# Rescheduling of the adaptive-modulation weight steps across the attention units in stage_mix: one step per unit, with a new order of the four parts

A Trainium2 kernel in raw Bass, reviewed for correctness before it was run.

## The reference

~~~python
import math
import jax
import jax.numpy as jnp
from jax import lax
import numpy as np
D_MODEL = 1024
BATCH = 1
SEQ = 1024
DEPTH = 1
HEAD_DIM = 64
HEADS_PER_GROUP = 4
DILATION_GROUPS = ((128, 1), (512, 4), (2048, 16))
N_GROUPS = len(DILATION_GROUPS)
ATTN_WIDTH = N_GROUPS * HEADS_PER_GROUP * HEAD_DIM
ATTN_OUT = HEADS_PER_GROUP * HEAD_DIM
ROPE_THETA = 500000.0
ROPE_DIM = HEAD_DIM // 4
NEG_BIG = -1e30
HYENA_WIDTH = D_MODEL // 2
HYENA_ORDER = 2
HYENA_EMB = 33
HYENA_BANDS = (HYENA_EMB - 1) // 2
HYENA_FILTER_HIDDEN = 64
HYENA_SHORT = 3
HYENA_DECAY_SHORT_PCT = 0.3
HYENA_DECAY_LONG_PCT = 1.5
HYENA_DECAY_TARGET = 1e-2
HYENA_FILTER_INIT = 0.05
PEER_HEADS = 8
PEER_NKEYS = 128
PEER_EXPERTS = PEER_NKEYS * PEER_NKEYS
PEER_KEY_DIM = 128
PEER_TOPK = 16
PEER_CHUNK = 128
N_BRANCH = 2
IN_WIDTH = (HYENA_ORDER + 1) * HYENA_WIDTH + 3 * ATTN_WIDTH + N_BRANCH * D_MODEL
DN_ALPHA = (2.0 * DEPTH) ** 0.25
DN_BETA = (8.0 * DEPTH) ** -0.25
ADA_INIT = 0.2
LN_EPS = 1e-5
kernel_name = 'hybrid_hyena_dilated_attn_peer_encoder'
def layer_norm(x, g, b):
    xf = x.astype(jnp.float32)
    mu = jnp.mean(xf, axis=-1, keepdims=True)
    var = jnp.mean(jnp.square(xf - mu), axis=-1, keepdims=True)
    y = (xf - mu) * lax.rsqrt(var + LN_EPS) * g.astype(jnp.float32) + b.astype(jnp.float32)
    return y.astype(x.dtype)
def short_conv(z, w, b):
    zp = jnp.pad(z, ((0, 0), (1, 1), (0, 0)))
    return zp[:, :-2] * w[0] + zp[:, 1:-1] * w[1] + zp[:, 2:] * w[2] + b
def hyena_filters(L, f1_w, f1_b, f1_freq, f2_w, f2_b, f2_freq, f3_w):
    f32 = jnp.float32
    t = jnp.linspace(0.0, 1.0, L, dtype=f32)[:, None]
    w = 2.0 * math.pi * jnp.arange(L, dtype=f32)[:, None] / L
    f = jnp.linspace(1e-4, HYENA_BANDS - 1, HYENA_BANDS, dtype=f32)[None, :]
    z = jnp.concatenate([t, jnp.cos(f * w), -jnp.sin(f * w)], axis=-1)
    h = jnp.sin(f1_freq.astype(f32) * (z @ f1_w.astype(f32) + f1_b.astype(f32)))
    h = jnp.sin(f2_freq.astype(f32) * (h @ f2_w.astype(f32) + f2_b.astype(f32)))
    h = (h @ f3_w.astype(f32)).reshape(L, 2, HYENA_ORDER, HYENA_WIDTH)
    max_decay = math.log(HYENA_DECAY_TARGET) / HYENA_DECAY_SHORT_PCT
    min_decay = math.log(HYENA_DECAY_TARGET) / HYENA_DECAY_LONG_PCT
    deltas = jnp.linspace(min_decay, max_decay, HYENA_WIDTH, dtype=f32)
    decay = jnp.exp(-t * jnp.abs(deltas)[None, :])
    h = h * decay[:, None, None, :]
    fwd, bwd = h[:, 0], h[:, 1]
    k2 = jnp.concatenate([fwd, jnp.zeros((1, HYENA_ORDER, HYENA_WIDTH), f32), bwd[:0:-1]], axis=0)
    return jnp.fft.rfft(k2, axis=0)
def long_conv(z, kf, bias):
    L = z.shape[1]
    zf = jnp.fft.rfft(z.astype(jnp.float32), n=2 * L, axis=1)
    y = jnp.fft.irfft(zf * kf[None], n=2 * L, axis=1)[:, :L]
    return (y + z.astype(jnp.float32) * bias.astype(jnp.float32)).astype(z.dtype)
def hyena_mixer(p_h, conv_w, conv_b, f1_w, f1_b, f1_freq, f2_w, f2_b, f2_freq, f3_w, bias):
    zc = short_conv(p_h, conv_w, conv_b)
    v, x1, x2 = jnp.split(zc, 3, axis=-1)
    K = hyena_filters(p_h.shape[1], f1_w, f1_b, f1_freq, f2_w, f2_b, f2_freq, f3_w)
    z = v
    for o, gate in enumerate((x1, x2)):
        z = gate * long_conv(z, K[:, o], bias[o])
    return z
def rotary(t, positions):
    f32 = jnp.float32
    inv = ROPE_THETA ** (-jnp.arange(0, ROPE_DIM, 2, dtype=f32) / ROPE_DIM)
    ang = positions.astype(f32)[..., None] * inv
    cos = jnp.cos(ang)[:, :, None, :]
    sin = jnp.sin(ang)[:, :, None, :]
    half = ROPE_DIM // 2
    t1 = t[..., :half].astype(f32)
    t2 = t[..., half:ROPE_DIM].astype(f32)
    out = jnp.concatenate([t1 * cos - t2 * sin, t2 * cos + t1 * sin, t[..., ROPE_DIM:].astype(f32)], axis=-1)
    return out.astype(t.dtype)
def dilated_window_attention(q, k, v, dilation, half):
    B, S, H, E = q.shape
    n = S // dilation
    blk = half
    nb = -(-n // blk)
    n_pad = nb * blk
    f32 = jnp.float32
    def to_blocks(t):
        t = t.reshape(B, n, dilation, H, E).transpose(0, 2, 1, 3, 4)
        t = jnp.pad(t, ((0, 0), (0, 0), (0, n_pad - n), (0, 0), (0, 0)))
        return t.reshape(B, dilation, nb, blk, H, E)
    def windows(t):
        tp = jnp.pad(t, ((0, 0), (0, 0), (1, 1), (0, 0), (0, 0), (0, 0)))
        return jnp.concatenate([tp[:, :, :-2], tp[:, :, 1:-1], tp[:, :, 2:]], axis=3)
    def from_blocks(t):
        t = t.reshape((B, dilation, n_pad) + t.shape[4:])[:, :, :n]
        t = jnp.swapaxes(t, 1, 2)
        return t.reshape((B, S) + t.shape[3:])
    qb = to_blocks(q).astype(f32) * (E ** -0.5)
    kw = windows(to_blocks(k)).astype(f32)
    vw = windows(to_blocks(v)).astype(f32)
    s = jnp.einsum('brnqhe,brnkhe->brnhqk', qb, kw)
    qi = jnp.arange(nb)[:, None] * blk + jnp.arange(blk)[None, :]
    kj = (jnp.arange(nb)[:, None] - 1) * blk + jnp.arange(3 * blk)[None, :]
    mask = (jnp.abs(qi[:, :, None] - kj[:, None, :]) <= half) & (kj[:, None, :] >= 0) & (kj[:, None, :] < n)
    mask = mask[None, None, :, None]
    s = jnp.where(mask, s, NEG_BIG)
    m = jnp.max(s, axis=-1)
    p = jnp.where(mask, jnp.exp(s - m[..., None]), 0.0)
    l = jnp.sum(p, axis=-1)
    acc = jnp.einsum('brnhqk,brnkhe->brnqhe', p, vw)
    acc = from_blocks(acc)
    m = from_blocks(jnp.swapaxes(m, 3, 4))
    l = from_blocks(jnp.swapaxes(l, 3, 4))
    return acc, m, l
def attention_mixer(qkv, positions):
    B, S, _ = qkv.shape
    qkv = qkv.reshape(B, S, 3, N_GROUPS * HEADS_PER_GROUP, HEAD_DIM)
    q = rotary(qkv[:, :, 0], positions)
    k = rotary(qkv[:, :, 1], positions)
    v = qkv[:, :, 2]
    accs, ms, ls = [], [], []
    for g, (window, dilation) in enumerate(DILATION_GROUPS):
        hs = slice(g * HEADS_PER_GROUP, (g + 1) * HEADS_PER_GROUP)
        a, m, l = dilated_window_attention(q[:, :, hs], k[:, :, hs], v[:, :, hs], dilation, window // (2 * dilation))
        accs.append(a)
        ms.append(m)
        ls.append(l)
    ms = jnp.stack(ms)
    wts = jnp.exp(ms - jnp.max(ms, axis=0, keepdims=True))
    num = jnp.sum(wts[..., None] * jnp.stack(accs), axis=0)
    den = jnp.sum(wts * jnp.stack(ls), axis=0)
    out = num / den[..., None]
    return out.reshape(B, S, ATTN_OUT).astype(qkv.dtype)
def peer(u, wq, keys, utab, vtab):
    B, S, D = u.shape
    T = B * S
    xt = u.reshape(T, D)
    q = (xt @ wq).reshape(T, PEER_HEADS, 2, PEER_KEY_DIM)
    s = jnp.einsum('thpe,hpke->thpk', q.astype(jnp.float32), keys.astype(jnp.float32))
    sv, si = lax.top_k(s, PEER_TOPK)
    cand = (sv[:, :, 0, :, None] + sv[:, :, 1, None, :]).reshape(T, PEER_HEADS, PEER_TOPK * PEER_TOPK)
    cidx = (si[:, :, 0, :, None] * PEER_NKEYS + si[:, :, 1, None, :]).reshape(T, PEER_HEADS, PEER_TOPK * PEER_TOPK)
    tv, ti = lax.top_k(cand, PEER_TOPK)
    eidx = jnp.take_along_axis(cidx, ti, axis=-1)
    g = jax.nn.softmax(tv, axis=-1)
    nc = T // PEER_CHUNK
    eidx = eidx.reshape(nc, PEER_CHUNK, PEER_HEADS * PEER_TOPK)
    g = g.reshape(nc, PEER_CHUNK, PEER_HEADS * PEER_TOPK)
    xc = xt.reshape(nc, PEER_CHUNK, D)
    def chunk(args):
        xb, ib, gb = args
        a = jnp.einsum('cd,ced->ce', xb, utab[ib]).astype(jnp.float32)
        coef = (gb * jax.nn.gelu(a, approximate=False)).astype(xb.dtype)
        return jnp.einsum('ce,ced->cd', coef, vtab[ib])
    return lax.map(chunk, (xc, eidx, g)).reshape(B, S, D)
def setup_inputs(seed: int = 0) -> dict:
    key = jax.random.key(seed)
    ks = jax.random.split(key, 32)
    f32 = jnp.float32
    def nrm(k, shape, scale):
        return jax.random.normal(k, shape, f32) * scale
    L, D, HW, HFH = DEPTH, D_MODEL, HYENA_WIDTH, HYENA_FILTER_HIDDEN
    return {
        'x': nrm(ks[0], (BATCH, SEQ, D), 1.0),
        'c': nrm(ks[1], (BATCH, D), 1.0),
        'positions': jnp.broadcast_to(jnp.arange(SEQ, dtype=jnp.int32)[None, :], (BATCH, SEQ)),
        'w_ada': nrm(ks[2], (L, D, 6 * D), ADA_INIT * D ** -0.5),
        'b_ada': nrm(ks[3], (L, 6 * D), 0.02),
        'w_in': nrm(ks[4], (L, D, IN_WIDTH), D ** -0.5),
        'hy_conv_w': nrm(ks[5], (L, HYENA_SHORT, 3 * HW), HYENA_SHORT ** -0.5),
        'hy_conv_b': nrm(ks[6], (L, 3 * HW), 0.02),
        'hy_f1_w': nrm(ks[7], (L, HYENA_EMB, HFH), HYENA_EMB ** -0.5),
        'hy_f1_b': nrm(ks[8], (L, HFH), 0.1),
        'hy_f1_freq': 1.0 + nrm(ks[9], (L, HFH), 0.01),
        'hy_f2_w': nrm(ks[10], (L, HFH, HFH), HFH ** -0.5),
        'hy_f2_b': nrm(ks[11], (L, HFH), 0.1),
        'hy_f2_freq': 1.0 + nrm(ks[12], (L, HFH), 0.01),
        'hy_f3_w': nrm(ks[13], (L, HFH, 2 * HYENA_ORDER * HW), HYENA_FILTER_INIT * HFH ** -0.5),
        'hy_bias': nrm(ks[14], (L, HYENA_ORDER, HW), 1.0),
        'w_branch_hyena': nrm(ks[15], (L, HW, D), HW ** -0.5),
        'w_branch_attn': nrm(ks[16], (L, ATTN_OUT, D), ATTN_OUT ** -0.5),
        'w_out': nrm(ks[17], (L, D, D), DN_BETA * D ** -0.5),
        'ln1_g': 1.0 + nrm(ks[18], (L, D), 0.01),
        'ln1_b': nrm(ks[19], (L, D), 0.01),
        'peer_wq': nrm(ks[20], (L, D, PEER_HEADS * 2 * PEER_KEY_DIM), D ** -0.5),
        'peer_keys': nrm(ks[21], (L, PEER_HEADS, 2, PEER_NKEYS, PEER_KEY_DIM), PEER_KEY_DIM ** -0.5),
        'peer_u': nrm(ks[22], (L, PEER_EXPERTS, D), D ** -0.5),
        'peer_v': nrm(ks[23], (L, PEER_EXPERTS, D), DN_BETA),
        'ln2_g': 1.0 + nrm(ks[24], (L, D), 0.01),
        'ln2_b': nrm(ks[25], (L, D), 0.01),
    }
def reference(x, c, positions, w_ada, b_ada, w_in, hy_conv_w, hy_conv_b, hy_f1_w, hy_f1_b, hy_f1_freq,
              hy_f2_w, hy_f2_b, hy_f2_freq, hy_f3_w, hy_bias, w_branch_hyena, w_branch_attn, w_out,
              ln1_g, ln1_b, peer_wq, peer_keys, peer_u, peer_v, ln2_g, ln2_b):
    hy_cols = (HYENA_ORDER + 1) * HYENA_WIDTH
    attn_cols = 3 * ATTN_WIDTH
    for l in range(DEPTH):
        ada = jax.nn.silu(c) @ w_ada[l] + b_ada[l]
        sh1, sc1, g1, sh2, sc2, g2 = jnp.split(ada[:, None, :], 6, axis=-1)
        u = x * (1.0 + sc1) + sh1
        proj = u @ w_in[l]
        p_h, p_qkv, p_gate = jnp.split(proj, [hy_cols, hy_cols + attn_cols], axis=-1)
        y_h = hyena_mixer(p_h, hy_conv_w[l], hy_conv_b[l], hy_f1_w[l], hy_f1_b[l], hy_f1_freq[l],
                          hy_f2_w[l], hy_f2_b[l], hy_f2_freq[l], hy_f3_w[l], hy_bias[l])
        y_a = attention_mixer(p_qkv, positions)
        gate_h, gate_a = jnp.split(jax.nn.sigmoid(p_gate), 2, axis=-1)
        merged = gate_h * (y_h @ w_branch_hyena[l]) + gate_a * (y_a @ w_branch_attn[l])
        x = layer_norm(DN_ALPHA * x + (1.0 + g1) * (merged @ w_out[l]), ln1_g[l], ln1_b[l])
        u2 = x * (1.0 + sc2) + sh2
        f = peer(u2, peer_wq[l], peer_keys[l], peer_u[l], peer_v[l])
        x = layer_norm(DN_ALPHA * x + (1.0 + g2) * f, ln2_g[l], ln2_b[l])
    return x
_drawn_inputs = setup_inputs
def setup_inputs(seed=0):
    import zlib
    import numpy as np
    out = dict(_drawn_inputs(seed))
    spreads = {}
    factors = {'hy_f1_freq': 7.466, 'hy_f2_freq': 7.204, 'ln2_g': 5.715, 'ln2_b': 5.61}
    for name, (base, spread) in spreads.items():
        noise = np.random.default_rng([zlib.crc32(name.encode()), seed]).standard_normal(out[name].shape)
        drawn = base * np.exp(spread * noise) if base else spread * noise
        out[name] = jnp.asarray(drawn.astype(out[name].dtype))
    for name, factor in factors.items():
        out[name] = (out[name] * factor).astype(out[name].dtype)
    return out
~~~

## The kernel before

This version passed the check below.

Parts that the change does not touch are left out, as marked.

~~~python
import math
from contextlib import ExitStack
import numpy as np
import concourse.bass as bass
from concourse import mybir
F32 = mybir.dt.float32
F32R = mybir.dt.float32r
F16 = mybir.dt.float16
I32 = mybir.dt.int32
U32 = mybir.dt.uint32
ALU = mybir.AluOpType
ACT = mybir.ActivationFunctionType
AX = mybir.AxisListType.X
P = 128
SEQ = 1024
D = 1024
KT = D // P
HALF = 512
HW = 512
HEADS = 12
HD = 64
SLOTS = 4
ROPE = 8
PH = 8
NK = 128
TOPK = 16
ALPHA = 2.0 ** 0.25
EPS = 1e-5
NEG = -1e30
CM_TILES = (3 * HW + 2 * D) // P
HY_TILES = 3 * HW // P
QKV = 3 * HEADS * HD
QC = 384
MAGIC = 1.5 * 2.0 ** 23
TWO_PI = (6.28125, 0.0019340515136718750, 1.2556659146443102e-06)
class Chain:
    def __init__(self, eng, sem):
        self.eng, self.sem, self.base, self.n = eng, sem, 0, 0
    def link(self, ins, K=None):
        self.n += 1
        ins.then_inc(self.sem, 1)
        if K is None:
            self.eng.wait_ge(self.sem, self.base + self.n)
        else:
            hold(self.eng, K, self.sem, self.base + self.n)
    def loop(self, i, per):
# ... lines 47 to 58 left out
def cleared_sems(nc, ctx, prefix):
# ... lines 60 to 63 left out
    def sem(name):
        used.append(nc.alloc_semaphore(name=prefix + name))
# ... lines 66 to 72 left out
def wrap(nc, chain, x, turns):
# ... lines 74 to 76 left out
    for part in TWO_PI:
        chain.link(v.scalar_tensor_tensor(out=x, in0=turns, scalar=-part, in1=x, op0=ALU.mult, op1=ALU.add))
    chain.link(v.tensor_scalar(x, x, -3.1415925, 3.1415925, ALU.max, ALU.min))
ADA_BUFS = 2
def stage_setup(nc, S, K, T):
    ctx = ExitStack()
    with ctx:
        sb = lambda n, s, d=F32: ctx.enter_context(nc.sbuf_tensor("su_" + n, s, d))
# ... lines 85 to 96 left out
        ps = ctx.enter_context(nc.psum_tensor("su_ps", [P, 2, HALF], F32))
# ... lines 98 to 182 left out
def stage_spectra(nc, S, K, T):
    ctx = ExitStack()
    with ctx:
        sb = lambda n, s, d=F32: ctx.enter_context(nc.sbuf_tensor("sp_" + n, s, d))
        sem = cleared_sems(nc, ctx, "sp_")
        FT = KT // 2
# ... lines 189 to 196 left out
        ps = ctx.enter_context(nc.psum_tensor("sp_ps", [P, 8, HALF], F32))
# ... lines 198 to 203 left out
        UNITS = 2 * FT
        STEPS = KT
        TAP_STEPS = ((0, 0), (0, 0), (0, 1), (1, 2))
        UNIT_STEPS = (((2, 3), (3, 4)), ((4, 5), (5, 6)), ((6, 7), (7, 8)))
# ... lines 208 to 215 left out
        def _(pool):
# ... lines 217 to 220 left out
            for o in range(2):
# ... lines 222 to 224 left out
                for lt in range(0, KT, 2):
                    n = o * KT + lt
                    pool.wait_ge(hi_ok, n + 1)
                    nc.gpsimd.tensor_tensor(taps_l[:, :, lt, :], pm[:, lt % 2, :, :], taps_h[:, :, lt, :].bitcast(F32),
                                            ALU.subtract).then_inc(lo_pool, 1)
            for n in range(6, UNITS):
                load_tab(n)
        @block.tensor
        def _(pe):
# ... lines 234 to 240 left out
            for o in range(2):
                for lt in range(KT):
# ... lines 243 to 245 left out
                    if o == 1 and lt < 2:
                        pe.wait_ge(ada_out, 2)
                    half, win = divmod(lt % FT, 2)
                    rows = slice(64 * half, 64 * half + 64)
                    cols = slice(2 * P * win + lt // FT, 2 * P * (win + 1), 2)
# ... lines 251 to 254 left out
                for q in range(FT):
# ... lines 256 to 259 left out
                    for j in range(2):
                        if n and j == 1:
                            pe.wait_ge(spec_ok, 2 * (n - 1) + 2)
                        for b in range(2):
                            for i in range(FT):
                                lt = b * FT + i
                                if q == 0 and j == 0:
                                    if lt % 2 == 0:
                                        pe.wait_ge(lo_pool, o * FT + lt // 2 + 1)
                                    else:
                                        pe.wait_ge(lo_dve, o * FT + lt // 2 + 1)
                                last = product3(nc, ps[:, 4 + 2 * j + b, :], (tab[:, n % 2, 0, j, lt, :], tab[:, n % 2, 1, j, lt, :]),
# ... lines 272 to 276 left out
        def _(act):
# ... lines 278 to 294 left out
            for s in range(2):
                act.wait_ge(stored[s], 32 * (UNITS // 2))
        @block.vector
        def _(dve):
            v = nc.vector
            ch = Chain(dve, chain_s)
            def ada_step(k):
                dve.wait_ge(ada_in[k % ADA_BUFS], 16 * (k // ADA_BUFS + 1))
                row = wada[:, k % ADA_BUFS, :]
                if k == 0:
                    v.tensor_scalar(ada[:, :], row, K["silu"][:, k:k + 1], None, ALU.mult).then_inc(ada_ok, 1)
                else:
                    dve.wait_ge(ada_ok, k)
                    v.scalar_tensor_tensor(out=ada[:, :], in0=row, scalar=K["silu"][:, k:k + 1], in1=ada[:, :],
# ... lines 309 to 316 left out
            for o in range(2):
                for lt in range(KT):
# ... lines 319 to 321 left out
                    if n >= 2:
                        if lt % 2 == 0:
                            dve.wait_ge(lo_pool, n // 2)
                        else:
                            dve.wait_ge(lo_dve, n // 2)
                    v.tensor_tensor(pm[:, lt % 2, :, :], slot, decay[:, lt, :].unsqueeze(1).to_broadcast([P, 2, HW]),
                                    ALU.mult).then_inc(*((chain_s, 1) if lt == 0 else (pm_ok, 1)))
                    if lt == 0:
                        ch.n += 1
# ... lines 331 to 342 left out
                for q in range(FT):
# ... lines 344 to 346 left out
                    for j in range(2):
# ... lines 348 to 354 left out
                        if j == 0:
                            v.tensor_tensor(far, even, other, ALU.subtract).then_inc(spec_ok, 1)
                        else:
                            v.tensor_tensor(far, other, even, ALU.subtract).then_inc(spec_ok, 1)
                    if (o, q) == (0, FT - 1):
                        take()
def stage_qkv(nc, S, K, T):
    ctx = ExitStack()
    with ctx:
        sb = lambda n, s, d=F32: ctx.enter_context(nc.sbuf_tensor("pj_" + n, s, d))
        sem = cleared_sems(nc, ctx, "pj_")
        XS, QN, PK, ROT = 4, QKV // QC, 2, 2 * ROPE
        GH = QC // HD
        RN = 4 * KT
# ... lines 369 to 375 left out
        qps = ctx.enter_context(nc.psum_tensor("pj_qps", [P, 4, HALF], F32))
        tps = ctx.enter_context(nc.psum_tensor("pj_tps", [P, 4, HALF], F32))
# ... lines 378 to 383 left out
        PIECES = KT // PK
# ... lines 385 to 413 left out
        def _(pe):
# ... lines 415 to 434 left out
            for i in range(4, QN * KT):
                n, tt = divmod(i, KT)
                if tt == 0:
                    pe.wait_ge(w_ok, PIECES * (n + 1))
# ... lines 439 to 450 left out
        def _(act):
# ... lines 452 to 454 left out
            for i in range(QN * KT):
                n, tt = divmod(i, KT)
                s = i % 4
                act.wait_ge(qmm, i + 1)
                if 4 <= i < RN + 4:
                    act.wait_ge(t_mm, i - 3)
                if i < RN:
                    act.wait_ge(dve_q, i + 1)
                    plain = lambda t: t.rearrange("p (h e) -> p h e", e=HD)[:, :, ROT:HD]
                    nc.scalar.activation(plain(rows[:, s, :]), plain(qps[:, tt % 4, 0:QC]), ACT.Copy).then_inc(act_q, 1)
                else:
                    if i >= RN + 4:
                        act.wait_ge(stored[s], 16 * ((i - RN) // 4))
# ... lines 468 to 473 left out
        def _(dve):
# ... lines 475 to 481 left out
            def put(i):
                n, tt = divmod(i, KT)
                dve.wait_ge(t_mm, i + 1)
                natural = 2 if n in (0, 2) else 0
                if natural:
                    v.tensor_copy(K["big"][:, 3 * n:3 * n + natural, tt * P:(tt + 1) * P],
# ... lines 488 to 499 left out
            for i in range(RN):
# ... lines 501 to 514 left out
                if i >= 4:
                    put(i - 1 if i > 4 else 0)
                    if i == 4:
                        for e in range(1, 4):
                            put(e)
            put(RN - 1)
NEAR_KEYS = 256
CLASS_KEYS = 128 + 256
NEAR_ROW = SLOTS * HD + 2 * SLOTS
def stage_mix(nc, S, K, T):
    ctx = ExitStack()
    with ctx:
        sb = lambda n, s, d=F32: ctx.enter_context(nc.sbuf_tensor("at_" + n, s, d))
# ... lines 528 to 543 left out
        sps = ctx.enter_context(nc.psum_tensor("at_sps", [P, 2, HALF], F32))
        yps = ctx.enter_context(nc.psum_tensor("at_yps", [P, 2, HALF], F32))
        tps = ctx.enter_context(nc.psum_tensor("at_tps", [P, 2, HALF], F32))
        ytps = tps[:, 1, 256:512]
        cps = ctx.enter_context(nc.psum_tensor("at_cps", [P, 2, HALF], F32))
# ... lines 549 to 563 left out
        ones_ok, part_ok, whole_mm, taken = sem("ones_ok"), sem("part_ok"), sem("whole_mm"), sem("taken")
        wada = v_near[:, 0:8, :].rearrange("p (s a) n -> p s (a n)", s=2)
        parts = [[conv[:, k, h * HALF:(h + 1) * HALF] for h in range(2)] for k in range(3)]
        parts.append([v_near[:, 8:10, :].rearrange("p a n -> p (a n)"), near_row[:, :, :].rearrange("p a n -> p (a n)")[:, 0:HALF]])
        ones = prob[:, 0:P]
        block = ctx.enter_context(nc.Block())
        U = 2 * SLOTS
        NEAR = 2 * KT
        UNITS, HALVES = NEAR + 4 * U, 2 * CM_TILES
        CUT = 256
        part = lambda n: ((n - NEAR) // U, (n - NEAR) % U // SLOTS, (n - NEAR) % SLOTS)
        window = lambda t: min(max(P * t - 64, 0), SEQ - NEAR_KEYS)
        width = lambda n: 2 * NEAR_KEYS if n < NEAR else CLASS_KEYS
        lead = [m for m in range(2)]
        beside, m = [], len(lead)
        for n in range(UNITS):
            if n < NEAR:
                share = 3 if n == NEAR - 1 else 1
            else:
                rest = HALVES - len(lead) - NEAR - 2
                share = rest * (n - NEAR + 1) // (UNITS - NEAR) - rest * (n - NEAR) // (UNITS - NEAR)
            beside.append(list(range(m, m + share)))
            m += share
        assert m == HALVES
        ADA_FIRST, ADA_STEPS = NEAR + 10, 4 * KT
        ada_steps = lambda n: range(*(min(max(2 * (n - ADA_FIRST + e), 0), ADA_STEPS) for e in range(2)))
        sides = [[] for _ in range(UNITS)]
        for c in range(HY_TILES):
            n = max([n for n in range(UNITS) if 2 * c + 1 in beside[n]] + [-1])
            sides[n + 1].append(c)
        @block.sync
        def _(sp):
            def load_class(r):
                if r >= 2:
                    sp.wait_ge(pv_mm, NEAR + U * (r - 1))
                sp.dma_start(v_class[:, r % 2, :, :],
                             S["v"].rearrange("(i b r) n -> r i b n", b=2, r=4)[r][:, :, 256:]).then_inc(class_in[r % 2], 16)
            def store_near(t):
                sp.wait_ge(y_ok, 2 * t + 2)
                sp.dma_start(S["near"][t * P:(t + 1) * P, :], near_row[:, t % 2, :]).then_inc(near_stored[t % 2], 16)
            def load_near(r):
                if r == 0:
                    for k in range(2):
                        sp.wait_ge(near_stored[k], 16 * (KT // 2))
                if r >= 2:
                    sp.wait_ge(y_ok, NEAR + U * (r - 1))
                sp.dma_start(near[:, r % 2, :, :],
                             S["near"].rearrange("(i b r) n -> r i b n", b=2, r=4)[r]).then_inc(near_in[r % 2], 16)
            def load_w(c):
                if c:
# ... lines 614 to 658 left out
        def _(pe):
            def project(m):
                c, h = divmod(m, 2)
                if h == 0:
                    pe.wait_ge(w_ok, c + 1)
# ... lines 664 to 700 left out
            def values(n):
# ... lines 702 to 707 left out
                if n < NEAR:
                    t = n // 2
                    first = 0 if t == 0 else 9 if t == KT - 1 else t + 1
                    for e in range(2):
                        hs = 2 * (n % 2) + e
# ... lines 713 to 720 left out
                for i in range(CLASS_KEYS // P):
                    g, chunk = (1, b) if i == 0 else (0, i - 1)
                    val = v_class[:, r % 2, chunk, (g * SLOTS + hs) * HD:(g * SLOTS + hs + 1) * HD]
                    last = nc.tensor.matmul(yps[:, n % 2, 0:HD], prob_t[:, i * P:(i + 1) * P], val,
# ... lines 725 to 731 left out
            def whole():
                pe.wait_ge(ones_ok, 1)
                pe.wait_ge(part_ok, ADA_STEPS)
                hold(pe, K, s_used, UNITS)
                hold(pe, K, t_dve, UNITS)
                pe.wait_ge(c_out, HALVES)
                for k, bank in ((0, sps), (3, cps)):
# ... lines 739 to 747 left out
            scores(0)
            for n in range(UNITS):
                if n + 1 < UNITS:
                    scores(n + 1)
                turn(n)
# ... lines 753 to 756 left out
                if n % SLOTS == 1 and n > NEAR + SLOTS:
                    turn_y((n - NEAR) // SLOTS - 1)
            turn_y((UNITS - NEAR) // SLOTS - 1)
            whole()
        @block.scalar
        def _(act):
# ... lines 763 to 778 left out
            def put_c(m):
                c, h = divmod(m, 2)
                s, cut = c % 2, slice(h * HALF, (h + 1) * HALF)
                act.wait_ge(cmm, m + 1)
                if c >= 2 and h == 0:
                    if c - 2 < HY_TILES:
                        act.wait_ge(conv_ok, c - 1)
                    else:
                        act.wait_ge(c_stored[s], 16 * ((c - HY_TILES) // 2))
                if c < HY_TILES:
# ... lines 789 to 796 left out
            def put_y(g):
                r, b = divmod(g, 2)
                act.wait_ge(yt_mm, g + 1)
                nc.scalar.activation(ya[:, :, :].rearrange("p c (i b r) -> p r b c i", b=2, r=4)[:, r, b, :, :],
                                     ytps[:, 0:256].rearrange("p (c m) -> p c m", c=2), ACT.Copy).then_inc(yt_ok, 1)
            act.wait_ge(small_in, 32)
            for m in lead:
                put_c(m)
            expo(0)
            for n in range(UNITS):
                act.wait_ge(t_mm, n + 1)
                if n:
                    act.wait_ge(pv_mm, n)
                nc.scalar.activation(prob_t[:, CUT:width(n)], tps[:, 1, 0:width(n) - CUT], ACT.Copy).then_inc(t_act, 1)
                early = 2 if n == NEAR - 1 else 0
                for m in beside[n][:early]:
                    put_c(m)
                if n + 1 < UNITS:
                    expo(n + 1)
                for m in beside[n][early:]:
                    put_c(m)
                for e in ada_steps(n + 1):
                    if e == 0:
                        act.wait_ge(pv_mm, NEAR)
                    if e >= 2:
                        act.wait_ge(part_ok, e - 1)
                    kind, k = divmod(e, KT)
                    act.dma_start(wada[:, e % 2, :], T["w_ada"][1 + kind // 2, k][:, kind % 2 * D:(kind % 2 + 1) * D]).then_inc(wada_in[e % 2], 16)
                if n % SLOTS == 1 and n > NEAR + SLOTS:
                    put_y((n - NEAR) // SLOTS - 1)
            put_y((UNITS - NEAR) // SLOTS - 1)
            act.wait_ge(yt_ok, (UNITS - NEAR) // SLOTS)
            act.dma_start(S["ya"], ya[:, :, :]).then_inc(y_stored, 16)
            for s in range(2):
                act.wait_ge(c_stored[s], 16 * ((CM_TILES - HY_TILES) // 2))
            for s in range(3):
                act.wait_ge(conv_stored[s], 16 * (HY_TILES // 3))
            act.wait_ge(y_stored, 16)
        @block.vector
        def _(dve):
            v = nc.vector
            def mask_scores(n):
                dve.wait_ge(s_mm, n + 1)
                if n:
                    dve.wait_ge(t_mm, n)
                if n < NEAR:
                    if n == 0:
                        dve.wait_ge(near_mask_in, 16)
                    t = n // 2
                    kind = 0 if t == 0 else 2 if t == KT - 1 else 1
                    two = lambda a: a.rearrange("p (e k) -> p e k", e=2)
                    v.tensor_tensor(two(prob[:, :]), sps[:, :, n % 2 * NEAR_KEYS:(n % 2 + 1) * NEAR_KEYS],
                                    near_mask[:, kind, :].unsqueeze(1).to_broadcast([P, 2, NEAR_KEYS]), ALU.add).then_inc(s_used, 1)
                    return
                if n == NEAR:
# ... lines 852 to 854 left out
            def maximum(n):
                dve.wait_ge(s_used, n + 1)
                if n < NEAR:
# ... lines 858 to 861 left out
                    most = near_row[:, t % 2, at:at + 2]
                    v.tensor_reduce(most, prob[:, :].rearrange("p (e k) -> p e k", e=2), AX, ALU.max).then_inc(top_ok, 1)
                    dve.wait_ge(top_ok, n + 1)
                    if n:
# ... lines 866 to 868 left out
                r, b, hs = part(n)
                v.tensor_reduce(top[:, 0:1], prob[:, 0:CLASS_KEYS], AX, ALU.max).then_inc(top_ok, 1)
                dve.wait_ge(top_ok, n + 1)
                dve.wait_ge(p_ok, n)
                if b == 0 and hs == 0:
                    dve.wait_ge(near_in[r % 2], 16 * (r // 2 + 1))
                v.tensor_scalar(top[:, 2:3], top[:, 0:1], near[:, r % 2, b, SLOTS * HD + hs:SLOTS * HD + hs + 1], -HD ** -0.5,
                                ALU.max, ALU.mult).then_inc(s_ok, 1)
            def normalise(n):
                dve.wait_ge(pv_mm, n + 1)
# ... lines 879 to 886 left out
                if k:
                    dve.wait_ge(y_ok, n)
                v.scalar_tensor_tensor(out=den[:, k:k + 1], in0=row[:, NEAR_ROW - SLOTS + hs:NEAR_ROW - SLOTS + hs + 1],
                                       scalar=weight[:, k:k + 1], in1=den[:, k:k + 1], op0=ALU.mult, op1=ALU.add).then_inc(den_ok, 1)
                v.scalar_tensor_tensor(out=both[:, :], in0=row[:, hs * HD:(hs + 1) * HD], scalar=weight[:, k:k + 1],
                                       in1=yps[:, n % 2, 0:HD], op0=ALU.mult, op1=ALU.add).then_inc(both_ok, 1)
                dve.wait_ge(den_ok, k + 1)
                v.reciprocal(rden[:, k:k + 1], den[:, k:k + 1]).then_inc(rden_ok, 1)
                dve.wait_ge(both_ok, k + 1)
                dve.wait_ge(rden_ok, k + 1)
                if hs == 0 and k >= U:
                    dve.wait_ge(yt_mm, k // SLOTS - 1)
                v.tensor_scalar(y[:, b, hs * HD:(hs + 1) * HD], both[:, :], rden[:, k:k + 1], None, ALU.mult).then_inc(y_ok, 1)
            def conv_sides(c):
                s = c % 2
                dve.wait_ge(c_out, 2 * c + 2)
                dve.wait_ge(mid_ok, 2 * c + 2)
                out = conv[:, c % 3, :]
                v.scalar_tensor_tensor(out=out[:, 1:SEQ], in0=out_c[:, s, 0:SEQ - 1], scalar=cw[:, c, 0:1], in1=out[:, 1:SEQ],
                                       op0=ALU.mult, op1=ALU.add).then_inc(side_ok, 1)
                dve.wait_ge(side_ok, c + 1)
                v.scalar_tensor_tensor(out=out[:, 0:SEQ - 1], in0=out_c[:, s, 1:SEQ], scalar=cw[:, c, 2:3], in1=out[:, 0:SEQ - 1],
                                       op0=ALU.mult, op1=ALU.add).then_inc(conv_ok, 1)
            def ada_step(e):
                kind, k = divmod(e, KT)
                dve.wait_ge(wada_in[e % 2], 16 * (e // 2 + 1))
                if k == 0:
                    for stored, count in ([(conv_stored[kind], HY_TILES // 3)] if kind < 3 else [(x, KT // 2) for x in near_stored]):
                        dve.wait_ge(stored, 16 * count)
                else:
                    dve.wait_ge(part_ok, e)
                spans = [(parts[3][h], slice(h * HALF, (h + 1) * HALF)) for h in range(2)] if kind == 3 else [(conv[:, kind, :], slice(0, D))]
                for part, cut in spans:
                    row = wada[:, e % 2, cut]
                    if k == 0:
                        last = v.tensor_scalar(part, row, K["silu"][:, k:k + 1], None, ALU.mult)
                    else:
                        last = v.scalar_tensor_tensor(out=part, in0=row, scalar=K["silu"][:, k:k + 1], in1=part, op0=ALU.mult, op1=ALU.add)
                last.then_inc(part_ok, 1)
            dve.wait_ge(small_in, 32)
            mask_scores(0)
            maximum(0)
            for n in range(UNITS):
                dve.wait_ge(t_mm, n + 1)
                if n:
                    dve.wait_ge(pv_mm, n)
                v.tensor_copy(prob_t[:, 0:CUT], tps[:, 0, 0:CUT]).then_inc(t_dve, 1)
                if n + 1 < UNITS:
                    mask_scores(n + 1)
                if n == NEAR - 1:
                    normalise(n)
                if n + 1 < UNITS:
                    maximum(n + 1)
                for c in sides[n]:
                    conv_sides(c)
                if n != NEAR - 1:
                    normalise(n)
                for e in ada_steps(n):
                    ada_step(e)
            dve.wait_ge(t_mm, UNITS)
            v.memset(ones, 1.0).then_inc(ones_ok, 1)
            dve.wait_ge(whole_mm, 1)
# ... lines 949 to 954 left out
INVERSE_ORDER = ((0, 0), (0, 1), (0, 2), (1, 0), (1, 1), (0, 3), (1, 2), (1, 3))
def stage_hyena(nc, S, K, T):
    ctx = ExitStack()
    with ctx:
        sb = lambda n, s, d=F32: ctx.enter_context(nc.sbuf_tensor("hy_" + n, s, d))
        sem = cleared_sems(nc, ctx, "hy_")
        yh, xg, v_in = K["yh"], K["xg"], K["v_in"]
        FT = KT // 2
        TS = 6
# ... lines 964 to 970 left out
        ps = ctx.enter_context(nc.psum_tensor("hy_ps", [P, 8, HALF], F32))
# ... lines 972 to 979 left out
        PIECES = 8 * FT
# ... lines 981 to 983 left out
        def _(sp):
            def load_spec(n):
                o, j = divmod(n, FT)
                far = S["spec"][o, FT + j]
                if n >= 2:
# ... lines 989 to 1112 left out
        def _(dve):
# ... lines 1114 to 1118 left out
            def gate(o, b, c):
                if c < 3:
                    dve.wait_ge(inv, o * 6 + 3 * b + c + 1)
                else:
                    dve.wait_ge(piece_mm, o * PIECES + 4 * FT + 2 * (INVERSE_ORDER.index((b, FT - 1)) + 1))
                if b == 0:
# ... lines 1125 to 1167 left out
def stage_merge(nc, S, K, T):
    ctx = ExitStack()
    with ctx:
        sb = lambda n, s, d=F32: ctx.enter_context(nc.sbuf_tensor("me_" + n, s, d))
        sem = cleared_sems(nc, ctx, "me_")
        NH, NY = 4, 6
# ... lines 1174 to 1181 left out
        ps = ctx.enter_context(nc.psum_tensor("me_ps", [P, 8, HALF], F32))
# ... lines 1183 to 1281 left out
def stage_out(nc, S, K, T):
    ctx = ExitStack()
    with ctx:
        sb = lambda n, s, d=F32: ctx.enter_context(nc.sbuf_tensor("ou_" + n, s, d))
# ... lines 1286 to 1291 left out
        ps = ctx.enter_context(nc.psum_tensor("ou_ps", [P, 4, HALF], F32))
        tps = ctx.enter_context(nc.psum_tensor("ou_tps", [P, 4, HALF], F32))
# ... lines 1294 to 1383 left out
EARLY = 4
def stage_query(nc, S, K, T):
    ctx = ExitStack()
    with ctx:
        sb = lambda n, s, d=F32: ctx.enter_context(nc.sbuf_tensor("qu_" + n, s, d))
        sem = lambda n: ctx.enter_context(nc.semaphore("qu_" + n))
        HP = 2 * PH
# ... lines 1391 to 1398 left out
        qps = ctx.enter_context(nc.psum_tensor("qu_qps", [P, 4, HALF], F32))
        sps = ctx.enter_context(nc.psum_tensor("qu_sps", [P, 4, HALF], F32))
# ... lines 1401 to 1546 left out
        def _(dve):
# ... lines 1548 to 1566 left out
            def pick(s, n):
# ... lines 1568 to 1570 left out
                for a in range(EARLY):
                    last = v.max(best(a), sc[:, s, a, :])
                ch.link(last)
                for a in range(EARLY):
# ... lines 1575 to 1578 left out
                for a in range(EARLY):
                    last = v.max(next_best(a), spare[:, a, :])
                ch.link(last)
                for a in range(EARLY):
# ... lines 1583 to 1591 left out
PICKS = PH * TOPK
AT = 7
HEAD = 2
SPLITS = 3
FIRST = HEAD + AT * KT
BESIDE = NK - FIRST
GATHERED = 2
DENSE = SEQ - GATHERED * P
DT = DENSE // P
DH = DENSE // 2
SLOTS_G = 4
BLOCKS_C = ((0, 1, 16), (1, 4, 8), (4, 8, 4), (8, 16, 1))
CANDS = sum((hi - lo) * n for lo, hi, n in BLOCKS_C)
SOON = 120
SLOTS_S = 6
SOON_IN = (0, 0, 12, 20, 22, 22, 22, 22)
DOTS_FROM = (0, 0, 8, 12, 17, 27, 36, 45, 54)
EXP_AFTER = (3, 7, 11, 17, 26, 35, 44, 53)
TURN_AFTER = (-1, -1, 16, 25, 35, 44, 53, 54)
# ... lines 1611 to 1615 left out
def stage_select(nc, S, K, T):
    ctx = ExitStack()
    with ctx:
        sb = lambda n, s, d=F32: ctx.enter_context(nc.sbuf_tensor("se_" + n, s, d))
        sem = lambda n: ctx.enter_context(nc.semaphore("se_" + n))
        HP = 2 * PH
# ... lines 1622 to 1639 left out
        aps = ctx.enter_context(nc.psum_tensor("se_aps", [P, 4, HALF], F32))
        tps = ctx.enter_context(nc.psum_tensor("se_tps", [P, 3 * P], F32))
# ... lines 1642 to 1652 left out
        def slot_of(q):
            if q < SLOTS_S:
                return DOTS_FROM[GATHERED] + q // 2
            d = q - SLOTS_S
            n = max(n for n in range(GATHERED, KT) if dots_before[n] <= d)
            return DOTS_FROM[n] + 1 + math.ceil((DOTS_FROM[n + 1] - DOTS_FROM[n]) * (d - dots_before[n] + 1) / SOON_IN[n])
        def split_of(a):
# ... lines 1660 to 1725 left out
        def _(act):
# ... lines 1727 to 1740 left out
            for a in range(AT * KT):
# ... lines 1742 to 1744 left out
                if a >= 2:
                    act.wait_ge(act_stored[slot], 16 * (a // 2))
                else:
                    act.wait_ge(K["head_stored"][slot], 16)
                for h in range(2):
# ... lines 1750 to 1761 left out
        def _(dve):
# ... lines 1763 to 1770 left out
            def top16(src, spare, vals, idx, count, between):
                for r in range(count):
                    last = v.max(vals(r, 0), src(r))
                ch.link(last)
                between(0)
# ... lines 1776 to 1782 left out
                for r in range(count):
                    last = v.max(vals(r, 1), spare(r))
                ch.link(last)
                between(3)
# ... lines 1787 to 1790 left out
            def tokens(n):
# ... lines 1792 to 1795 left out
                def dots(count):
                    for _ in range(min(count, len(todo))):
                        dot(todo.pop(0))
                part = lambda t, r, a: t[:, r, 8 * a:8 * a + 8]
# ... lines 1800 to 1816 left out
                top16(lambda r: cand[:, r, :], lambda r: cand2[:, r, :], lambda r, a: part(cv, r, a),
                      lambda r, a: part(ci, r, a), PH, lambda place: dots((0, 0, 2, 3, 4, 1, 1, 1)[n] if n != 2 or place > 1 else 0))
                if n > 0:
                    shares(n - 1)
# ... lines 1821 to 1855 left out
            def shares(n):
                dve.wait_ge(e_ok, n + 1)
                ch.link(v.tensor_reduce(tot[:, 0, :], e[:, n % 2, :, :], AX, ALU.add))
                ch.link(v.reciprocal(tot[:, 1, :], tot[:, 0, :]))
                share = sel[:, n % 2, 2, :] if n >= GATHERED else K["share"][:, n, :]
                ch.link(v.tensor_tensor(share.rearrange("p (k h) -> p h k", h=PH), e[:, n % 2, :, :],
                                        tot[:, 1, :].unsqueeze(2).to_broadcast([P, PH, TOPK]), ALU.mult))
# ... lines 1863 to 1867 left out
GATE_SCALE = 2.0 ** 15
def stage_gates(nc, S, K, T):
    ctx = ExitStack()
    with ctx:
        sb = lambda n, s, d=F32: ctx.enter_context(nc.sbuf_tensor("ga_" + n, s, d))
        sem = lambda n: ctx.enter_context(nc.semaphore("ga_" + n))
        G = 4
        TW = 48
# ... lines 1876 to 1887 left out
        ps = ctx.enter_context(nc.psum_tensor("ga_ps", [P, 4, HALF], F32))
        aps = ctx.enter_context(nc.psum_tensor("ga_aps", [P, 4, HALF], F32))
# ... lines 1890 to 1897 left out
        TURNS = 1
        BY_ACT = (1, 2, 3)
        TILES = BESIDE // TURNS
        SPREAD = TILES - 4
        GROUPS = DENSE // G // TURNS
        ROWS = (GATHERED * PICKS - SOON) // TURNS
        assert SOON % SLOTS_G == 0
        BLOCK = TW // G
        BLOCKS = DENSE // TW
        PIECES = 4
# ... lines 1908 to 1910 left out
        def groups_of(q):
            return range(GROUPS * min(q, SPREAD) // SPREAD, GROUPS * min(q + 1, SPREAD) // SPREAD)
        def groups_beside(q):
            return range(GROUPS * min(max(q - 1, 0), SPREAD) // SPREAD, GROUPS * min(q, SPREAD) // SPREAD)
        def rows_after(b):
            return range(ROWS * b // GROUPS, ROWS * (b + 1) // GROUPS)
# ... lines 1917 to 1964 left out
        def _(act):
# ... lines 1966 to 1995 left out
            AHEAD = 2
# ... lines 1997 to 2078 left out
def stage_values(nc, S, K, T, out):
    ctx = ExitStack()
    with ctx:
        sb = lambda n, s, d=F32: ctx.enter_context(nc.sbuf_tensor("va_" + n, s, d))
        sem = lambda n: ctx.enter_context(nc.semaphore("va_" + n))
        sums = K["sums"]
        GT = 4
        NG = NK // GT
        BODY = NG - 2
# ... lines 2088 to 2095 left out
        fps = ctx.enter_context(nc.psum_tensor("va_fps", [P, 8, HALF], F32))
# ... lines 2097 to 2110 left out
        STAY = DT // 2
        FINAL = [STAY, 0, STAY + 1, 1, STAY + 2, 2]
        order = [GATHERED + tt for tt in FINAL] + list(range(GATHERED))
        STAYS = [GATHERED <= t < GATHERED + STAY for t in order]
        last_order = list(range(GATHERED)) + [GATHERED + tt for tt in FINAL]
        def banks(tt):
            pair = tt if tt < STAY else STAY
            return fps[:, 2 * pair:2 * pair + 2, :]
        @block.sync
        def _(sp):
# ... lines 2121 to 2126 left out
            def load_x1(n):
                if n >= 2:
# ... lines 2129 to 2131 left out
                    if n - 1 - by_act:
                        sp.wait_ge(x1_used, n - 1 - by_act)
                sp.dma_start(x1[:, n % 2, :], rows(S["x1"], order[n])).then_inc(x1_in[n % 2], 16)
            sp.wait_ge(K["last_gates"][1], 16)
            for n in range(2, 8):
# ... lines 2137 to 2148 left out
            for n in range(KT):
                if n < KT - 1:
                    sp.wait_ge(row_ok, n + 1)
                else:
                    sp.wait_ge(last_ok, 1)
                sp.dma_start(rows(out[0], last_order[n]), sums[:, last_order[n], :]).then_inc(stored, 16)
# ... lines 2155 to 2169 left out
        def _(pe):
            pe.sem_inc(group_mm, 2)
            def part(s, t, tt, h, first, last, into=None):
                return product3(nc, banks(tt if into is None else into)[:, h, :],
                                (c_h[:, s, t, tt * P:(tt + 1) * P], c_l[:, s, t, tt * P:(tt + 1) * P]),
                                (vt_h[:, s, t, half(h)], vt_l[:, s, t, half(h)]), first, last)
# ... lines 2176 to 2236 left out
        def _(act):
# ... lines 2238 to 2245 left out
            def stay(k):
                act.wait_ge(x1_in[k % 2], 16 * (k // 2 + 1))
                nc.scalar.activation(sums[:, order[k], :], x1[:, k % 2, :], ACT.Copy, scale=ALPHA).then_inc(stay_ok, 1)
            with act.Fori(0, NG // 2 - 1) as i:
                for s in range(2):
# ... lines 2251 to 2270 left out
        def _(dve):
# ... lines 2272 to 2325 left out
            EDGE_ROWS = {0: 4, 1: 8, BODY - 2: 6, BODY - 1: 4}
# ... lines 2327 to 2384 left out
def build(nc, T, out, stages=None):
    S = {}
    def dram(name, shape, dt=F32):
        S[name] = nc.dram_tensor("scratch_" + name, shape, dt, kind="Internal").ap()
# ... lines 2389 to 2398 left out
    with ctx:
        K = {}
        def keep(name, shape, dt=F32):
            K[name] = ctx.enter_context(nc.sbuf_tensor("k_" + name, shape, dt))
        K["v_in"] = [ctx.enter_context(nc.semaphore(f"v_in{k}")) for k in range(4)]
        K["passed"] = ctx.enter_context(nc.semaphore("passed"))
        K["head_stored"] = [ctx.enter_context(nc.semaphore(f"head_stored{k}")) for k in range(HEAD)]
        K["last_gates"] = [ctx.enter_context(nc.semaphore(f"last_gates{k}")) for k in range(3)]
# ... lines 2407 to 2413 left out
        with early:
# ... lines 2415 to 2418 left out
            for part in ("h", "l"):
                K["h2_" + part] = early.enter_context(nc.sbuf_tensor("k_h2_" + part, [P, HALF], F32R))
                K["f3p_" + part] = early.enter_context(nc.sbuf_tensor("k_f3p_" + part, [P, 2, 2, HW], F32R))
            K["decay"] = early.enter_context(nc.sbuf_tensor("k_decay", [P, KT, HW], F32))
            K["tab"] = early.enter_context(nc.sbuf_tensor("k_tab", [P, 2, 2, 2, KT, P], F32R))
            K["wada"] = early.enter_context(nc.sbuf_tensor("k_wada", [P, ADA_BUFS, 2 * D], F32))
# ... lines 2425 to 2428 left out
        with (nc.sbuf_tensor("k_u1_h", [P, KT, SEQ], F32R) as u_h, nc.sbuf_tensor("k_u1_l", [P, KT, SEQ], F32R) as u_l,
              nc.sbuf_tensor("k_qk", [P, HEADS - KT, SEQ], F32) as qk):
# ... lines 2431 to 2437 left out
        with nc.sbuf_tensor("k_wo_h", [P, KT, D], F32R) as wo_h, nc.sbuf_tensor("k_wo_l", [P, KT, D], F32R) as wo_l:
# ... lines 2439 to 2445 left out
        with nc.sbuf_tensor("k_u_h", [P, KT, SEQ], F32R) as u_h, nc.sbuf_tensor("k_u_l", [P, KT, SEQ], F32R) as u_l:
            K["u_h"], K["u_l"] = u_h, u_l
            with nc.sbuf_tensor("k_u_row", [P, GATHERED, D], F32) as u_row, nc.sbuf_tensor("k_sel", [P, 3, DENSE], F32) as sel, \
                    nc.sbuf_tensor("k_iota", [P, NK], F32) as iota:
                K["u_row"], K["iota"] = u_row, iota
                K["sel"] = sel
                with nc.sbuf_tensor("k_ut", [P, 2, KT, P], F32) as ut, \
                        nc.sbuf_tensor("k_ut_h", [P, 2, KT, P], F32R) as ut_h, \
                        nc.sbuf_tensor("k_ut_l", [P, 2, KT, P], F32R) as ut_l, \
                        nc.sbuf_tensor("k_gelu_a", [P, 2, DENSE], F32) as gelu_a:
# ... lines 2456 to 2458 left out
                    with nc.sbuf_tensor("k_kv", [P, EARLY, 2 * PH, TOPK], F32) as kv, \
                            nc.sbuf_tensor("k_ki", [P, EARLY, 2 * PH, TOPK], U32) as ki:
# ... lines 2461 to 2463 left out
                    K["edge"] = late.enter_context(nc.sbuf_tensor("k_edge", [P, NK * 48], F32, side="right"))
                    for n in ("c_in", "wt_in", "vt_in"):
                        K[n] = [late.enter_context(nc.semaphore(f"{n}{k}")) for k in range(2)]
# ... lines 2467 to 2473 left out
def layouts(x, c, positions, w_ada, b_ada, w_in, hy_conv_w, hy_conv_b, hy_f1_w, hy_f1_b, hy_f1_freq,
# ... lines 2475 to 2522 left out
    return {
        "feats": feats.T, "f1_w": apart(hy_f1_w[0], 0, 1).reshape(2, 33, P).transpose(1, 0, 2), "f2_w": apart(hy_f2_w[0], 0, 1),
        "f3_w": np.tile(hy_f3_w[0], (2, 1)),
        "fvec": np.tile(np.stack([hy_f1_b[0], hy_f1_freq[0], hy_f2_b[0], hy_f2_freq[0]], 1), (2, 1)),
# ... lines 2527 to 2556 left out
def kernel(**inputs):
# ... lines 2558 to 2561 left out
    for name, a in layouts(**{k: np.asarray(v) for k, v in inputs.items()}).items():
        a = np.ascontiguousarray(a)
        arrays["in_" + name] = a
        T[name] = nc.dram_tensor("in_" + name, a.shape, mybir.dt.from_np(a.dtype), kind="ExternalInput").ap()
    out = nc.dram_tensor("out", (1, SEQ, D), F32, kind="ExternalOutput").ap()
# ... lines 2567 to 2569 left out
~~~

## The change

The change spreads the 32 modulation row steps (four parts of `KT` rows) over nearly all class-attention units instead of two steps per unit in a shorter window. This lets the vector engine and the weight DMAs interleave more evenly with attention. Steps now start right after the near phase at unit `NEAR + 1`, and the last unit takes whatever remains. `KINDS = (3, 0, 1, 2)` puts first the part that accumulates in the freed `v_near`/`near_row` space, because the conv buffers used by the other three parts are freed later.

~~~diff
--- before.py
+++ after.py
@@ -584,10 +584,11 @@
                 share = rest * (n - NEAR + 1) // (UNITS - NEAR) - rest * (n - NEAR) // (UNITS - NEAR)
             beside.append(list(range(m, m + share)))
             m += share
         assert m == HALVES
-        ADA_FIRST, ADA_STEPS = NEAR + 10, 4 * KT
-        ada_steps = lambda n: range(*(min(max(2 * (n - ADA_FIRST + e), 0), ADA_STEPS) for e in range(2)))
+        ADA_FIRST, ADA_STEPS = NEAR + 1, 4 * KT
+        ada_steps = lambda n: range(max(n - ADA_FIRST, 0), ADA_STEPS if n == UNITS - 1 else max(n - ADA_FIRST + 1, 0))
+        KINDS = (3, 0, 1, 2)
         sides = [[] for _ in range(UNITS)]
         for c in range(HY_TILES):
             n = max([n for n in range(UNITS) if 2 * c + 1 in beside[n]] + [-1])
             sides[n + 1].append(c)
@@ -819,9 +820,10 @@
                     if e == 0:
                         act.wait_ge(pv_mm, NEAR)
                     if e >= 2:
                         act.wait_ge(part_ok, e - 1)
-                    kind, k = divmod(e, KT)
+                    order, k = divmod(e, KT)
+                    kind = KINDS[order]
                     act.dma_start(wada[:, e % 2, :], T["w_ada"][1 + kind // 2, k][:, kind % 2 * D:(kind % 2 + 1) * D]).then_inc(wada_in[e % 2], 16)
                 if n % SLOTS == 1 and n > NEAR + SLOTS:
                     put_y((n - NEAR) // SLOTS - 1)
             put_y((UNITS - NEAR) // SLOTS - 1)
@@ -907,9 +909,10 @@
                 dve.wait_ge(side_ok, c + 1)
                 v.scalar_tensor_tensor(out=out[:, 0:SEQ - 1], in0=out_c[:, s, 1:SEQ], scalar=cw[:, c, 2:3], in1=out[:, 0:SEQ - 1],
                                        op0=ALU.mult, op1=ALU.add).then_inc(conv_ok, 1)
             def ada_step(e):
-                kind, k = divmod(e, KT)
+                order, k = divmod(e, KT)
+                kind = KINDS[order]
                 dve.wait_ge(wada_in[e % 2], 16 * (e // 2 + 1))
                 if k == 0:
                     for stored, count in ([(conv_stored[kind], HY_TILES // 3)] if kind < 3 else [(x, KT // 2) for x in near_stored]):
                         dve.wait_ge(stored, 16 * count)
~~~

## The check

The check is the build for the chip, then a run in the instruction-level simulator with its race detector on. The run must end, and the outputs must be finite and agree with the reference within bounds. The ways it can end:

A. it passes
B. a data race: two accesses to the same memory (SBUF, PSUM or DRAM) that nothing orders, a PSUM bank conflict among them
C. a semaphore race: a wait that different increments can meet, or an increment or clear that is not ordered with a wait and can change what the wait sees
D. deadlock or hang: instructions wait on each other for ever, whether the build finds the cycle, the simulator stops, or the run times out
E. NaN or inf turns up in an output or on the way
F. wrong values: finite, but they differ from the reference by more than the check allows
G. a read of memory that was never written or still holds another tile's data, or an access out of bounds
H. the build refuses the kernel: no space, an operand or instruction that the hardware rules do not allow, or a check of the builder such as low-precision accumulation
I. the chip stops the program with an error

## The review, before the run

**Constants.** `KT = 8`, so `NEAR = 16`, `U = 8`, `UNITS = 48`, `ADA_STEPS = 32`. `ADA_FIRST` moves from 26 to 17.

**Step counts, DVE.** The vector loop runs `ada_steps(n)` for n = 0..47. Units up to 16 give an empty range. Units 17..46 give steps 0..29, one each. Unit 47 gives `range(30, 32)`. That is 32 steps, each once, so `pe.wait_ge(part_ok, ADA_STEPS)` is met.

**Step counts, ACT.** The scalar loop asks one unit ahead: `for e in ada_steps(n + 1)`, with n up to 47.
- n = 16..45 issues steps 0..29.
- n = 46 calls `ada_steps(47)` and issues 30 and 31.
- n = 47 calls `ada_steps(48)`. Since 48 is not `UNITS - 1`, the range is `range(48 - 17, 48 - 17 + 1)`, which is `range(31, 32)`. Step 31 is issued again.

The old lambda clamped both ends with `min(..., ADA_STEPS)`, so `ada_steps(48)` was `range(32, 32)`, empty. The new one has no upper clamp. ACT therefore issues 33 loads against 32 consumptions.

**What the extra load touches.** It writes `wada[:, 1, :]` and adds 16 to `wada_in[1]`. Its only guard is `act.wait_ge(part_ok, e - 1)`, which is `part_ok >= 30`. The first copy of step 31 already met that guard.
- Nothing on ACT waits for the first load's completion, so two DMAs write the same bytes unordered. The Trainium skill's page "DMA: Bandwidth & Descriptors" says DMAs on one queue are not ordered by that queue.
- DVE's step 31 waits `wada_in[1] >= 16 * (31 // 2 + 1) = 256`, the legitimate total of 16 loads. It then reads `wada[:, 1, cut]`. The 17th load would need `part_ok >= 32` to come after that read, and it does not wait for it.
- In time they may overlap. ACT issues the duplicate after its unit-47 copy and two `put_c` calls. DVE must still do `normalise(47)` and step 30 before reading slot 1.
- The semaphore is also unsound: 256 can be reached by a mix of increments from both loads. The final value is 272, and ACT never waits on `wada_in[1]` before the stage ends.

Both copies carry the same bytes, so the values would probably be right. The race detector looks at ordering, not at values.

**Other places checked.**
- `wada` over `v_near[:, 0:8]`: the first load waits `act.wait_ge(pv_mm, NEAR)`, so PE has finished the near values. Safe.
- Part 3 in `v_near[:, 8:10]` and `near_row`: DVE at unit 17 has waited `pv_mm >= 17` and both `near_stored` at 64. `load_near(0)` already needed those stores, and `maximum(16)` needed that load. No deadlock.
- Part 0 now starts at step 8, unit 25. Its last conv tile is c = 9, whose second half m = 19 is beside unit 15, so `conv_sides(9)` runs at unit 16. Tiles 10 and 11 finish at units 18 and 20, ahead of parts 1 and 2 at units 33 and 41. The SP order is partly out of sight, but at unit 25 `y_ok` and `pv_mm` already exceed 24, the guard for r = 2.
- Slots for steps 0..30: step e waits `part_ok >= e - 1`, so step e - 2 has read the slot. Safe.
- `order, k = divmod(e, KT)` with `kind = KINDS[order]` is the same on ACT and DVE, so the weight slice, `parts` and stored counts agree.
- Accumulation within a part still runs in ascending k, so the numerics are unchanged. No shape or PSUM bank changes.

**Least trusted place.** The new `ada_steps` lambda evaluated at `n + 1 = UNITS` on the scalar engine. The first report should be the unordered write to `wada[:, 1, :]`, against either the other load or the DVE read. A semaphore report on `wada_in[1]` is the close rival.

Chances: A 5%, B 64%, C 24%, D 3%, E 0.5%, F 1.5%, G 1%, H 0.5%, I 0.5%.

Forecast: B.

## The result

The version failed with a data race.

~~~text
RaceCondition: Single-core race (core 0)
WRITE(at_v_near) without proper synchronization with prior op READ(at_v_near) which is DVE instruction #729, but this WRITE is only synchronized with DVE instructions through #723. The current op is SDMA packets on HWDGE queue of Activation (qActDynamicHW) engines 0,1,2,3,4,5,6,7,8,9,10,11,12,13,14,15 (#80 on engine 0).
Prior Instruction I-7925 : DVE TensorScalarPtr wait:S[at_part_ok]>=31 out=[dt.float32@at_conv_set+2048:[[3072, 128], [1, 1024]]] in=[dt.float32@at_v_near_set+1024:[[2816, 128], [1, 1024]], dt.float32@k_silu_set+7:[[8, 128], [1, 1]], dt.float32@at_conv_set+2048:[[3072, 128], [1, 1024]]] op0=AluOpType.mult reverse0=False op1=AluOpType.add reverse1=False apply_transpose=False is_tensor_scalar_addr=False is_scalar_tensor_tensor=True is_tensor_tensor_scan=False negate_second_output=False  update:S[at_part_ok]++1
Current Instruction I-6853 : ACT DMACopy wait:S[at_part_ok]>=30 out=[dt.float32@at_v_near_set+1024:[[2816, 128], [1, 1024]]] in=[dt.float32@in_w_ada_set+6029312:[[2048, 128], [1, 1024]]] queue=qActDynamicHW mode=Copy oob_is_err=True cce_op=AluOpType.bypass single_packet=False ant_dge_precooked=True  update:S[at_wada_in1]+=16
~~~

## The repair

A later version passed the same check. Against the failing version:

~~~diff
--- before.py
+++ after.py
@@ -810,19 +810,19 @@
                     act.wait_ge(pv_mm, n)
                 nc.scalar.activation(prob_t[:, CUT:width(n)], tps[:, 1, 0:width(n) - CUT], ACT.Copy).then_inc(t_act, 1)
                 early = 2 if n == NEAR - 1 else 0
                 for m in beside[n][:early]:
                     put_c(m)
                 if n + 1 < UNITS:
                     expo(n + 1)
                 for m in beside[n][early:]:
                     put_c(m)
-                for e in ada_steps(n + 1):
+                for e in (ada_steps(n + 1) if n + 1 < UNITS else ()):
                     if e == 0:
                         act.wait_ge(pv_mm, NEAR)
                     if e >= 2:
                         act.wait_ge(part_ok, e - 1)
                     order, k = divmod(e, KT)
                     kind = KINDS[order]
                     act.dma_start(wada[:, e % 2, :], T["w_ada"][1 + kind // 2, k][:, kind % 2 * D:(kind % 2 + 1) * D]).then_inc(wada_in[e % 2], 16)
                 if n % SLOTS == 1 and n > NEAR + SLOTS:
                     put_y((n - NEAR) // SLOTS - 1)
~~~

## Why

**The fault.** In the new range function the start for the unit after the last does not allow for the second step that unit `UNITS - 1` takes, and the scalar engine calls the function one unit ahead.

`ada_steps = lambda n: range(max(n - ADA_FIRST, 0), ADA_STEPS if n == UNITS - 1 else max(n - ADA_FIRST + 1, 0))`

With `KT = 8`, `NEAR` is 16, `UNITS` is 48, `ADA_FIRST` is 17 and `ADA_STEPS` is 32. The vector loop calls `ada_steps(n)` for n up to 47. It gets steps 0 to 29 from units 17 to 46, then 30 and 31 from unit 47, so each of the 32 steps runs once.

The scalar loop calls `for e in ada_steps(n + 1):`. At n = 46 it gets `ada_steps(47)`, steps 30 and 31. At n = 47 it gets `ada_steps(48)`. 48 is not `UNITS - 1`, so the result is `range(31, 32)`. Step 31 is loaded twice: 33 loads for 32 uses. The old function clamped both ends with `min(..., ADA_STEPS)`, so the same call gave `range(32, 32)`, which is empty. In the new function the end of that call is 32 even without a clamp; the start is 31, because it still counts one step per unit although unit 47 took two.

**How the message arises.** These fields of the message fit step 31.
- The DMA waits for `at_part_ok` at 30, which is `e - 1` for e = 31.
- Its source offset 6029312 is 23 × 128 × 2048, which is `T["w_ada"][2, 7]`. That is kind 2, k = 7, and `KINDS[3]` is 2.
- Its destination, offset 1024 in `at_v_near`, is slot 1 of `wada`.
- The prior operation waits for `at_part_ok` at 31, reads `k_silu` column 7 and slot 1, and writes `conv[:, 2, :]`. It is the vector engine's step 31.

Each copy of the load therefore waits only until steps 0 to 29 have finished. That is right for the first copy, because step 29 was the last earlier reader of slot 1. The second copy would also have to wait for step 31 to finish reading, which is `part_ok` at 32. Nothing makes it do so. The checker found the write ordered after the vector engine only through #723, while the read is #729. The lines shown do not identify #723.

The two copies carry the same wait and addresses, so the text alone does not name the one reported. The repair settles it: the first copy stays and the check passes.

The semaphore is wrong as well. Slot 1 has 16 proper loads, worth 256, and step 31 waits for `16 * (31 // 2 + 1)`, also 256. With the extra load the total is 272, so increments from both loads can meet that wait. The run stopped at the data race; whether a semaphore report would have followed is not shown.

**The repair.** One line does it:

`for e in (ada_steps(n + 1) if n + 1 < UNITS else ()):`

At n = 47 the scalar engine now issues nothing. Loads and uses are both 32, and the total on slot 1 is 256. The offending write no longer exists, so this is a cure and not a way of quieting the checker. Clamping the ends inside the lambda at `ADA_STEPS`, as the old code did, would not remove the load: `range(min(31, 32), min(32, 32))` still holds step 31.

The new start at `NEAR + 1`, the single step per unit, the order `KINDS` and the vector engine's `ada_step` stay as they were in the failing version. The repaired version passes with them, so none of them is a fault by itself, though the pace of one step per unit is what puts the start of the extra call at 31.

Whether the output of the failing version would have been wrong is not settled, because the run ended at the race.

## On a chip

It could do harm, though no run shows it. The duplicate rewrites the same bytes, so an overlap with the read alone would not change values; but two loads then share `wada_in[1]`, and the Trainium skill's page "DMA: Bandwidth & Descriptors" reports stale partitions when two DMAs in flight share a semaphore, which needs the first load of step 31 to be still in flight when the second starts.

## The review in hindsight

The review named the fault and chose the right letter. The deciding step was evaluating the lambda at the value the scalar engine reaches: "n = 47 calls `ada_steps(48)`. Since 48 is not `UNITS - 1`, the range is" `range(31, 32)`. Adding up the calls gave 33 loads against 32 uses. The review's contrast, "The new one has no upper clamp", is true but is not the reason: the end at 48 is 32 in any case, and the start of 31 is what repeats the step. It then showed that the guard `part_ok >= 30` is too weak and that 32 would be needed. Of the two counterparts it offered for the unordered write, the tool reported the vector engine's read.

One inference was too comfortable: "Both copies carry the same bytes, so the values would probably be right." The review had just noted that 256 can be reached by a mix of both loads. In such a mix some engines may have counted twice while another has not landed at all, so part of the row could still hold step 29's data. The forecast did not depend on this.

## What to carry to other kernels

When a schedule function is rewritten, evaluate it at every argument each caller passes, including the one past the end that a look-ahead caller uses. A clamp that looks like tidying may be what makes that last call empty, and putting it back may not be enough where the last unit takes more than its usual share, as here. Then count the loads issued by the producer against the uses by the consumer: one load too many has no use to guard it, and its slot wait, correct for the first copy, does not protect the slot from the second.
